# A change to a kernel

A Trainium2 kernel in Tile. Each change is traced through the code before it is run; then its result is given, and at the end why.

## The inputs

From the reference program:

~~~python
D_MODEL = 2048
BATCH = 1
SEQ = 256
DEPTH = 1
N_META = 16
LN_EPS = 1e-5
ALPHA = (2 * DEPTH) ** 0.25
BETA = (8 * DEPTH) ** -0.25
POOL_WINDOWS = (2, 4, 8, 16)
N_POOL_GROUPS = len(POOL_WINDOWS)
POOL_GROUP_DIM = D_MODEL // 8
POOL_WIDTH = N_POOL_GROUPS * POOL_GROUP_DIM
SSD_HEAD_DIM = 64
SSD_WIDTH = 3 * D_MODEL // 2
SSD_HEADS = SSD_WIDTH // SSD_HEAD_DIM
SSD_GROUPS = 8
SSD_STATE = 128
CONV_K = 4
CHUNK = 128
DT_MIN = 0.001
DT_MAX = 0.1
CONV_DIM = SSD_WIDTH + 2 * SSD_GROUPS * SSD_STATE
MIX_WIDTH = POOL_WIDTH + SSD_WIDTH
IN_WIDTH = POOL_WIDTH + SSD_WIDTH + CONV_DIM + SSD_HEADS
PEER_HEADS = 8
PEER_NKEYS = 128
PEER_EXPERTS = PEER_NKEYS * PEER_NKEYS
PEER_TOPK = 16
PEER_QDIM = 256
PEER_BLOCK = 256
kernel_name = "hymba_pool_ssd_peer_deepnorm"
_first_inputs = setup_inputs
_narrow_inputs = setup_inputs
~~~

The reference program's inputs, by name, type and shape:

~~~text
x: float32 [1, 256, 2048]
meta_tokens: float32 [16, 2048]
ln_in_g: float32 [2048]
ln_in_b: float32 [2048]
w_in: float32 [1, 2048, 9264]
pool_w: float32 [1, 4, 256, 256]
pool_scale: float32 [1, 1024]
conv_w: float32 [1, 4, 5120]
conv_b: float32 [1, 5120]
dt_bias: float32 [1, 48]
A_log: float32 [1, 48]
D_skip: float32 [1, 48]
ssd_norm_g: float32 [1, 3072]
w_out: float32 [1, 4096, 2048]
ln1_g: float32 [1, 2048]
ln1_b: float32 [1, 2048]
peer_wq: float32 [1, 2048, 2048]
peer_keys: float32 [1, 2, 128, 128]
peer_u: float32 [1, 16384, 2048]
peer_v: float32 [1, 16384, 2048]
ln2_g: float32 [1, 2048]
ln2_b: float32 [1, 2048]
~~~

## The kernel

This version passes the check below. Parts that the changes do not touch are left out, as marked.

~~~python
import math
from contextlib import ExitStack
import numpy as np
import concourse.bass as bass
import concourse.tile as tile
from concourse import mybir
from concourse.masks import make_identity
from concourse._compat import with_exitstack
F32 = mybir.dt.float32
F32R = mybir.dt.float32r
F16 = mybir.dt.float16
U32 = mybir.dt.uint32
AF = mybir.ActivationFunctionType
ALU = mybir.AluOpType
AX = mybir.AxisListType
PSUM = bass.MemoryType.PSUM
DRAM = bass.MemoryType.DRAM
P = 128
NMETA = 16
NL1 = 3
NLB = 4
NDB = 2
HALF = {1: (64, P - NDB, 52, 12, 39), 0: (0, 64, 53, 13, 40)}
ROW = 257
DB = {h: HALF[h][2] * P for h in HALF}
T = 256
L = NMETA + T
D = 2048
KC = D // P
EPS = 1e-5
ALPHA = 2.0 ** 0.25
NH = 48
NG = 8
RH = 6
NEG = -3.0e38
GSC = 16384.0
# ... lines 37 to 39 left out
def tile_layer(ctx: ExitStack, tc: tile.TileContext, x, meta, pk, pk48, w_in, w_dt, w_pool,
# ... lines 41 to 43 left out
    const = ctx.enter_context(tc.tile_pool(name="const", bufs=1))
    wst = ctx.enter_context(tc.tile_pool(name="wst", bufs=3))
    psp = ctx.enter_context(tc.tile_pool(name="psp", bufs=8, space=PSUM))
    dram = ctx.enter_context(tc.tile_pool(name="dram", bufs=1, space=DRAM))
    def ps_tile(name):
        return psp.tile([P, 512], F32, tag="ps", name=name)
    AHEAD = 3
    RT_TICKS = 3
    W_ORDER = [w_dt[kh] for kh in range(2)]
    W_ORDER += [w_in[j, kh] for j in range(72) for kh in range(2)]
    W_ORDER += [w_out[k * P:(k + 1) * P, dh * 1024:(dh + 1) * 1024] for dh in range(2) for k in range(32)]
    W_ORDER += [wq[j, kh] for j in range(16) for kh in range(2)]
    W_ORDER += [u[b, kh] for b in range(P) for kh in range(2)]
    def slot_blocks(half, end):
        _, _, n, s, e = HALF[half]
        a, ab, b = list(range(s)), list(range(s, e)), list(range(e, n))
        late = b[len(b) - end:]
        rest = a + b[:len(b) - end]
        seq = []
        while ab or rest:
            if ab:
                seq.append((ab.pop(0), (0, 1)))
            if rest:
                k = rest.pop(0)
                seq.append((k, (0,) if k < s else (1,)))
        return [(half, k, tts) for k, tts in seq] + [(half, k, (1,)) for k in late]
    V_BLOCKS = [("d", b, (0, 1)) for b in range(P - NDB, P)] + slot_blocks(1, 0) + slot_blocks(0, NLB)
    LOOP_AT = NDB + HALF[1][2]
    for i, (what, b, _) in enumerate(V_BLOCKS):
        for dh in range(2):
            W_ORDER.append(v[b * P:(b + 1) * P, dh * 1024:(dh + 1) * 1024] if what == "d" else (i, dh))
    issued = []
    used = [0]
    held = {}
    def next_unit():
        while len(issued) < min(used[0] + 1 + AHEAD, len(W_ORDER)):
# ... lines 80 to 84 left out
            else:
                n = src.shape[-1]
                raw = wst.tile([P, 1024], F32, tag="raw", name="raw", bufs=3)
                nc.sync.dma_start(raw[:, :n], src)
            wh = wp.tile([P, 1024], F32R, tag="wh", name="wh", bufs=wb)
            wl = wp.tile([P, 1024], F32R, tag="wl", name="wl", bufs=wb)
# ... lines 91 to 97 left out
    side = []
    def tick(n=1):
        while n and side:
            try:
                next(side[0])
                n -= 1
            except StopIteration:
                side.pop(0)
    def drain():
        tick(1 << 30)
    def split(dh, dl, src):
        act.copy(dh, src)
        dve.tensor_sub(dl, src, dh.bitcast(F32))
    ident = const.tile([P, P], F32, name="ident")
    make_identity(nc, ident)
    mixs = ExitStack()
    mixp = mixs.enter_context(tc.tile_pool(name="mixp", bufs=1))
    pkt = mixp.tile([P, C_END], F32, name="pkt")
    pool.dma_start(pkt, pk)
    pkh = const.tile([NH, 2], F32, name="pkh")
    pool.dma_start(pkh, pk48)
    eps_t = const.tile([P, 1], F32, name="eps_t")
    dve.memset(eps_t, EPS)
    mv_in = const.tile([P, 2, 2], F32, name="mv_in")
    rs_in = const.tile([P, 2], F32, name="rs_in")
    def col(base, i):
        return pkt[:, base + i:base + i + 1]
    def rstd_of(dst, var, n=P, scale=1.0):
        act.activation(dst, var, AF.Sqrt, bias=eps_t[:n], scale=scale)
        dve.reciprocal(dst, dst)
    def split(dh, dl, src):
        act.copy(dh, src)
        dve.tensor_sub(dl, src, dh.bitcast(F32))
    def normed_T(dh, dl, k, ps, n, gbase, bbase, bp):
        full = bp.tile([P, L], F32, tag="full", name="full", bufs=3)
        if k % 2:
            act.activation(full[:, :n], ps[:, :n], AF.Identity, bias=col(bbase, k), scale=col(gbase, k))
            act.copy(dh, full[:, :n])
        else:
            act.activation(dh, ps[:, :n], AF.Identity, bias=col(bbase, k), scale=col(gbase, k))
            dve.tensor_scalar(full[:, :n], ps[:, :n], col(gbase, k), col(bbase, k), ALU.mult, ALU.add)
        dve.tensor_sub(dl, full[:, :n], dh.bitcast(F32))
    mixH = mixp.tile([P, 32, T], F32R, name="mixH")
    mixL = mixp.tile([P, 32, T], F32R, name="mixL")
    front = ExitStack()
    hTp = front.enter_context(tc.tile_pool(name="hTp", bufs=1))
    hTH = hTp.tile([P, KC, L], F32R, name="hTH")
    hTL = hTp.tile([P, KC, L], F32R, name="hTL")
    with tc.tile_pool(name="ln0", bufs=1) as lp:
        xm = lp.tile([NMETA, D], F32, name="xm")
        xmq = lp.tile([NMETA, D], F32, name="xmq")
        xs = [lp.tile([P, D], F32, name=f"x0_{i}") for i in range(2)]
        st = lp.tile([P, 2, 4, 6], F32, name="st")
        sm = lp.tile([NMETA, 4], F32, name="sm")
        nb = lp.tile([P, 2], F32, name="nb")
# ... lines 153 to 158 left out
        act.activation(xmq, xm, AF.Identity, accum_out=sm[:, 0:1])
# ... lines 160 to 186 left out
    sp = front.enter_context(tc.tile_pool(name="ssd", bufs=2, reuse_waits="tile"))
    mask = sp.tile([P, 416], F32, name="mask", bufs=1)
    pool.memset(mask, 1.0)
    for c0, n, base in ((0, 256, 16), (256, 144, 0), (400, 16, 0)):
        pool.affine_select(mask[:, c0:c0 + n], mask[:, c0:c0 + n], [[1, n]], ALU.is_ge, 0.0,
                           base=base, channel_multiplier=-1)
    ones = sp.tile([P, L], F32, name="ones", bufs=1)
    pool.memset(ones, 1.0)
    def mm_unit(ps, xh, xl, kh, m, n, t0=0):
        wh, wl = next_unit()
        for w, xx, first, last in ((wh, xh, kh == 0, False), (wh, xl, False, False), (wl, xh, False, kh == 1)):
            for k in range(8):
                pe.matmul(ps[:m, :n], w[:, k * m:(k + 1) * m], xx[:, kh * 8 + k, t0:],
                          start=first and k == 0, stop=last and k == 7)
    def proj(t0, m=P):
        ps = ps_tile("psj")
        for kh in range(2):
            mm_unit(ps, hTH, hTL, kh, m, L - t0, t0)
            tick()
        return ps
    dtT = sp.tile([NH, L], F32, name="dtT", bufs=1)
    cT = sp.tile([NH, L], F32, name="cT", bufs=1)
    cdt = sp.tile([P, 3, 2, NH], F32, name="cdt", bufs=1)
    cd = dram.tile([NH, L], F32, name="cd")
    STILE = ((0, P), (P, P), (2 * P, NMETA))
    def dt_steps(ps):
        t0, t1, t2, t3 = (sp.tile([NH, L], F32, tag="y", name="dtt", bufs=4) for _ in range(4))
# ... lines 214 to 217 left out
        a = sp.tile([NH, 1], F32, name="a48", bufs=1)
# ... lines 219 to 236 left out
    def dt_nat_steps():
        for i, (s0, n) in enumerate(STILE):
            pt = ps_tile("pt")
            pe.transpose(pt[:n, 0:NH], cT[:, s0:s0 + n], ident[:NH, :NH])
            pe.transpose(pt[:n, NH:2 * NH], dtT[:, s0:s0 + n], ident[:NH, :NH])
            dve.tensor_copy(cdt[:n, i].rearrange("p a b -> p (a b)"), pt[:n, :2 * NH])
            yield
    def pool_in(gi):
        w = 2 << gi
        t0 = (NMETA + 1 - w) // 2 * 2
        m0, n = NMETA - t0, L - t0
        pooled = []
        for cc in range(2):
            ps = proj(t0)
            pt = sp.tile([P, L], F32, tag="acc", name="pp", bufs=3)
# ... lines 252 to 254 left out
            for j in range(gi + 1):
                s2 = sp.tile([P, L], F32, tag="pw", name="pw", bufs=2)
# ... lines 257 to 259 left out
            po = sp.tile([P, T], F32, tag="po", name="po", bufs=4)
# ... lines 261 to 263 left out
    def pool_steps(gi, pooled):
        wp = sp.tile([P, 2, 256], F32, tag="wp", name="wp", bufs=1)
        pool.dma_start(wp, w_pool[gi])
        yield
        for dc in range(2):
# ... lines 269 to 272 left out
            mt = sp.tile([P, T], F32, tag="mt", name="mt")
# ... lines 274 to 276 left out
    def conv(ch, t0, tag, bufs):
        ps = proj(t0)
        n = L - t0
        acc = sp.tile([P, L], F32, tag="acc", name="acc", bufs=3)
        act.activation(acc[:, :n], ps[:, :n], AF.Identity, bias=col(C_CB, ch), scale=col(C_CW, 4 * ch + 3))
        for j in (1, 2, 3):
            dve.scalar_tensor_tensor(acc[:, j:n], ps[:, :n - j], col(C_CW, 4 * ch + 3 - j), acc[:, j:n],
                                     ALU.mult, ALU.add)
        d0 = 0 if t0 == 0 else NMETA - t0
        o = sp.tile([P, n - d0], F32, tag=tag, name=tag, bufs=bufs)
        act.activation(o, acc[:, d0:n], AF.Silu)
        return o
    def group_steps(g, bT, cc, xT, zs):
        clb = sp.tile([P, RH, L], F32, tag="clb", name="clb", bufs=1)
        pool.dma_start(clb, cd[g * RH:(g + 1) * RH, :].partition_broadcast(P))
        ps = ps_tile("pcb")
# ... lines 293 to 295 left out
        cb = sp.tile([P, 416], F32, tag="cb", name="cb")
# ... lines 297 to 300 left out
        for i, (s0, n) in enumerate(STILE):
# ... lines 302 to 304 left out
            xi = sp.tile([n, 3 * P], F32, tag=f"xd{i}", name=f"xd{i}", bufs=2 if i < 2 else 1)
# ... lines 306 to 312 left out
        def decay(j):
            e = sp.tile([P, 2, 400], F32, tag="e", name="e", bufs=2)
            ec = sp.tile([NMETA, 2, 16], F32, tag="ec", name="ec")
# ... lines 316 to 327 left out
        def weigh(j):
            e, ec = es[j]
            dve.tensor_mul(e, e, cb[:, None, :400].to_broadcast([P, 2, 400]))
            dve.tensor_mul(ec, ec, cb[:NMETA, None, 400:].to_broadcast([NMETA, 2, 16]))
# ... lines 332 to 335 left out
        for j in range(3):
# ... lines 337 to 341 left out
            py = ps_tile("py")
# ... lines 343 to 347 left out
            y = sp.tile([P, L], F32, tag="y", name="y", bufs=4)[:, :T]
            dve.scalar_tensor_tensor(y, xT[j][:, NMETA:], col(C_DS, 3 * g + j), py[:, :T], ALU.mult, ALU.add)
            dve.tensor_mul(y, y, zs[j])
            sq = sp.tile([P, T], F32, tag="sq", name="sq")
# ... lines 352 to 361 left out
        rt = sp.tile([P, T], F32, tag="rt", name="rt", bufs=1)
# ... lines 363 to 365 left out
        for j in range(3):
            m = 8 + 3 * g + j
            mt = sp.tile([P, T], F32, tag="mt", name="mt")
# ... lines 369 to 371 left out
    ps = ps_tile("psj")
# ... lines 373 to 379 left out
    for g in range(NG):
# ... lines 381 to 385 left out
        for j in range(3):
            pz = proj(NMETA)
            z = sp.tile([P, T], F32, tag="zs", name="zs", bufs=4)
            act.activation(z, pz[:, :T], AF.Silu)
            zs.append(z)
    h1d = dram.tile([2, P, D], F32, name="h1d")
    def hold(first, n, hp):
        for i in range(first, first + n):
            held[i] = (hp, n)
    def wide_pass(units, lhs, po, body=None, LAST=3):
        def mms(i, cols, ops):
            mh, ml, wh, wl = ops
            for mm, w, first, last in ((mh, wh, i == 0, False), (ml, wh, False, False),
                                       (mh, wl, False, i == len(units) - 1)):
                for tt, n in cols:
                    pe.matmul(po[tt][n], mm[:, tt * P:(tt + 1) * P], w[:, n * 512:(n + 1) * 512],
                              start=first, stop=last)
        late = []
# ... lines 404 to 422 left out
    def w_out_body(i):
        tick()
        if i == 20:
            drain()
            front.close()
            lp = ln1.enter_context(tc.tile_pool(name="ln1", bufs=1, reuse_waits="tile"))
            lnp.append(lp)
            gb = [lp.tile([P, D], F32, tag=f"gb{q}", name=f"gb{q}") for q in range(2)]
            for q in range(2):
                pool.dma_start(gb[q], ln_nat[q:q + 1, :].partition_broadcast(P))
            for tt in range(2):
                h = lp.tile([P, D], F32, tag=f"h{tt}", name=f"h{tt}")
# ... lines 435 to 439 left out
                sts.append(lp.tile([P, 4, 6], F32, name=f"sts{tt}"))
            for q in range(2):
                gb1.append(lp.tile([P, D], F32, tag=f"gb{q}", name=f"g1b{q}"))
# ... lines 443 to 445 left out
    def w_out_body1(i):
        if i == 0:
            h1ps.append(ctx.enter_context(tc.tile_pool(name="h1p", bufs=1, side="right", reuse_waits="tile")))
            h1ps.append(h1ps[0].tile([P, KC, T], F32R, tag="h1H", name="h1H"))
            h1ps.append(h1ps[0].tile([P, KC, T], F32R, tag="h1L", name="h1L"))
            lw = lws.enter_context(tc.tile_pool(name="lw", bufs=1, side="right", reuse_waits="tile"))
            hold(2 + 144 + 64 - NL1, NL1, lw)
    for dh in range(2):
        po = [[ps_tile("pso") for _ in range(2)] for _ in range(2)]
        wp = wide_pass(range(32), lambda k: (mixH[:, k], mixL[:, k]), po, w_out_body if dh == 0 else w_out_body1,
                  LAST=0 if dh == 0 else NL1)
        for tt in range(2):
# ... lines 458 to 465 left out
    h1p, h1H, h1L = h1ps
    mv = lp.tile([P, 2, 2], F32, name="mv1")
    rs = lp.tile([P, 2], F32, name="rs1")
    nb1 = lp.tile([P, 2], F32, name="nb1")
    for tt in range(2):
# ... lines 471 to 482 left out
        ps = ps_tile("pst1")
        for tt in range(2):
            pe.transpose(ps[:, tt * P:(tt + 1) * P], hs[tt][:, k * P:(k + 1) * P], ident)
        normed_T(h1H[:, k], h1L[:, k], k, ps, T, C_L1G, C_L1B, lp)
    a_half = [None, None]
    def nat_steps():
        for tt in range(2):
            pool.tensor_mul(hs[tt], hs[tt], gb1[0])
            yield
            pool.tensor_add(hs[tt], hs[tt], gb1[1])
            pool.dma_start(h1d[tt], hs[tt])
            yield
    def u_block(b):
        ps = ps_tile("psu")
        for kh in range(2):
            mm_unit(ps, h1H, h1L, kh, P, T)
        if b < 64:
            act.activation(a_half[0][:, b, :T], ps[:, :T], AF.Gelu)
        else:
            act.activation(ps[:, :T], ps[:, :T], AF.Gelu)
            g = a_half[1][:, b - 64, :T]
            dve.tensor_mul(g if b < P - NDB else a_dense[:, b - (P - NDB)], g, ps[:, :T])
    acd = {h: dram.tile([DB[h] + 64 * P, ROW], F32, name=f"acd{h}") for h in HALF}
    counts = [None, None]
    pos = [None, None]
    bounds = [None, None]
    def number(half):
        pool.iota(a_half[half].bitcast(U32)[:, :, T], [[P, 64]], base=half * 64 * P, channel_multiplier=1)
    def slot_steps(half):
        lo, hi, nblk, s, e = HALF[half]
        n = hi - lo
        cnt = counts[half][:, :2 * 64].rearrange("p (t i) -> p t i", i=64)[:, :, :n]
        f = ohp.tile([P, 2, 64], F32, tag="o1", name="f", bufs=2)[:, :, :n]
        m = ohp.tile([P, 3, 64], F32, tag="o2", name="m", bufs=2)[:, :, :n]
        cs = ohp.tile([P, 3, 64], F32, tag="o2", name="cs", bufs=2)[:, :, :n]
        den = ohp.tile([P, 64], F32, tag="o1", name="den", bufs=2)[:, :n]
        sm = slp.tile([P, 16], F32, tag="sm", name="slsm")
        ones_s = ohp.tile([P, P], F16, tag="oe", name="ones_s", bufs=2)
        tri = ohp.tile([P, P], F16, tag="oe", name="tri", bufs=2)
        pool.memset(ones_s, 1.0)
        pool.affine_select(tri, ones_s, [[1, P]], ALU.is_ge, 0.0, base=-1, channel_multiplier=-1)
        pool.iota(den, [[P, n]], base=DB[half], channel_multiplier=1, allow_small_or_imprecise_dtypes=True)
        dve.tensor_scalar(f, cnt, 1.0, None, ALU.min)
        dve.tensor_mul(m[:, 1], f[:, 0], f[:, 1])
        dve.tensor_sub(m[:, 0], f[:, 0], m[:, 1])
        dve.tensor_sub(m[:, 2], f[:, 1], m[:, 1])
        for c in range(3):
            dve.tensor_tensor_scan(cs[:, c], ones_s[:, :n], m[:, c], 0.0, ALU.mult, ALU.add)
        tot = slp.tile([P, 4], F16, tag="tot", name="tot")
        dve.tensor_copy(tot[:, 0:3], cs[:, :, n - 1])
        yield
        ps = ps_tile("psl")
        pe.matmul(ps[:, 0:3], tri, tot[:, 0:3], start=True, stop=True)
        pe.matmul(ps[:, 4:7], ones_s, tot[:, 0:3], start=True, stop=True)
        dve.tensor_copy(sm[:, 3:6], ps[:, 4:7])
        dve.tensor_add(sm[:, 4:5], sm[:, 4:5], sm[:, 3:4])
        dve.tensor_add(sm[:, 5:6], sm[:, 5:6], sm[:, 4:5])
        dve.tensor_scalar(sm[:, 8:11], ps[:, 0:3], 1.0, None, ALU.subtract)
        dve.tensor_add(sm[:, 9:11], sm[:, 9:11], sm[:, 3:5])
        dve.tensor_scalar(sm[:, 12:13], sm[:, 3:4], float(s * P), None, ALU.is_ge)
        for c, most in ((4, e), (5, nblk)):
            dve.scalar_tensor_tensor(sm[:, 12:13], sm[:, c:c + 1], float(most * P), sm[:, 12:13],
                                     ALU.is_le, ALU.mult)
        fits = sm[:, 12:13]
        bd = const.tile([1, 1], mybir.dt.int32, name=f"bound{half}")
        dve.tensor_scalar(bd, fits[0:1], float(-n), float(n), ALU.mult, ALU.add)
        bounds[half] = bd
        yield
        for c in range(3):
            dve.scalar_tensor_tensor(cs[:, c], cs[:, c], sm[:, 8 + c:9 + c], m[:, c], ALU.add, ALU.mult)
            if c:
                dve.tensor_add(cs[:, 0], cs[:, 0], cs[:, c])
                dve.tensor_add(m[:, 0], m[:, 0], m[:, c])
        dve.tensor_scalar(m[:, 0], m[:, 0], fits, None, ALU.mult)
        dve.tensor_sub(cs[:, 0], cs[:, 0], den)
        dve.tensor_mul(cs[:, 0], cs[:, 0], m[:, 0])
        dve.tensor_add(cs[:, 0], cs[:, 0], den)
        po = slp.tile([P, 64], U32, name=f"pos{half}", bufs=1)
        dve.tensor_copy(po[:, :n], cs[:, 0])
        pos[half] = po
        yield
    def scatter(half, b):
        i = pool.indirect_dma_start(
            out=acd[half][:, :], out_offset=bass.IndirectOffsetOnAxis(ap=pos[half][:, b:b + 1], axis=0),
            in_=a_half[half][:, b, :], in_offset=None)
        i = getattr(i, "ins", i)
        if b:
            tc.declare_no_dep(i, group=f"rows{half}", reason="rows of their own")
        tc.add_to_no_dep_group(f"rows{half}", i)
    def zero_steps():
        z = rp.tile([P, ROW], F32, name="zero")
        pool.memset(z, 0.0)
        yield
        per = 7
        for h in HALF:
            for k in range(0, DB[h] // P, per):
                n = min(per, DB[h] // P - k)
                pool.dma_start(acd[h][k * P:(k + n) * P, :].rearrange("(r p) c -> p r c", p=P),
                               z[:, None, :].to_broadcast([P, n, ROW]))
                yield
    def gate_steps(half):
        io = iota[:, half * 64:(half + 1) * 64]
        pg = None
        ohs = []
        for t0 in range(0, T + 4, 4):
            if t0 < T:
                o2 = ohp.tile([P, 4, P], F16, tag="o2", name="o2", bufs=2)
                oe = ohp.tile([P, 4, 64], F16, tag="oe", name="oe", bufs=2)
                o1 = ohp.tile([P, 4, 2, 64], F16, tag="o1", name="o1", bufs=2)
                i1, i2 = (it[:, t0:t0 + 4].unsqueeze(2) for it in iT)
                dve.tensor_tensor(o2, iota[:, None, :].to_broadcast([P, 4, P]), i2.to_broadcast([P, 4, P]),
                                  ALU.is_equal)
                dve.tensor_tensor(oe, io[:, None, :].to_broadcast([P, 4, 64]), i1.to_broadcast([P, 4, 64]),
                                  ALU.is_equal)
                (pool if half else dve).tensor_mul(o1, oe.unsqueeze(2).to_broadcast([P, 4, 2, 64]),
                               gT[:, t0:t0 + 4, :].unsqueeze(3).to_broadcast([P, 4, 2, 64]))
                ohs.append((o2, o1, oe))
            if t0 >= 4:
                o2, o1, oe = ohs.pop(0)
                s = t0 - 4
                if s == 0:
                    counts[half] = ps_tile("pcnt")
                if s % 8 == 0:
                    pg = ps_tile("pg")
                for j in range(4):
                    t = s + j
                    c = t // P * 64
                    pe.matmul(counts[half][:, c:c + 64], o2[:, j], oe[:, j], start=t % P == 0,
                              stop=t % P == P - 1)
                for j in range(4):
                    c = (s % 8 + j) * 64
                    for q in range(2):
                        pe.matmul(pg[:, c:c + 64], o2[:, j], o1[:, j, q], start=q == 0, stop=q == 1)
                if s % 8 == 4:
                    av = a_half[half][:, :, s - 4:s + 4].rearrange("p i t -> p t i")
                    pv = pg.rearrange("p (t i) -> p t i", i=64)
                    if half == 0:
                        dve.scalar_tensor_tensor(av, pv, 1.0 / GSC, av, ALU.mult, ALU.mult)
                    else:
                        act.activation(av, pv, AF.Copy, scale=1.0 / GSC)
            yield
    rps = ExitStack()
    ap1s = ExitStack()
    rp = rps.enter_context(tc.tile_pool(name="route", bufs=1, side="right", reuse_waits="tile"))
    kt = rp.tile([P, 2, P], F32, name="kt")
    pool.dma_start(kt, keys)
    qT = rp.tile([P, 16, T], F32, name="qT")
    r_i = [rp.tile([P, 2, P], F32, name=f"ri{i}") for i in range(2)]
    r_c = rp.tile([P, 2, P], F32, name="rc")
    iota = const.tile([P, P], F16, name="iota")
    pool.iota(iota, [[1, P]], base=0, channel_multiplier=0, allow_small_or_imprecise_dtypes=True)
    def route_steps(h):
        for tt in range(2):
            sc = rp.tile([P, 2, P], F32, tag="sc", name="sc", bufs=2)
# ... lines 637 to 642 left out
            vv = rp.tile([P, 2, 16], F32, tag="vv", name="vv", bufs=2)
            ii = rp.tile([P, 2, 16], U32, tag="ii", name="ii", bufs=2)
            fi = rp.tile([P, 2, 16], F32, tag="fi", name="fi", bufs=2)
            for i in range(2):
                wk = rp.tile([P, P], F32, tag="wk", name="wk", bufs=2)
# ... lines 648 to 654 left out
            cand = rp.tile([P, 16, 16], F32, tag="cand", name="cand", bufs=2)
# ... lines 656 to 658 left out
            cw = rp.tile([P, 256], F32, tag="cw", name="cw", bufs=1)
            ci = rp.tile([P, 16], U32, tag="ci", name="ci", bufs=2)
# ... lines 661 to 668 left out
            for i in range(2):
                pi = rp.tile([P, 16], U32, tag="pi", name="pi", bufs=2)
                pf = rp.tile([P, 16], F32, tag="pf", name="pf", bufs=2)
# ... lines 672 to 676 left out
                eq = rp.tile([P, 16, 16], F32, tag="eq", name="eq", bufs=2)
# ... lines 678 to 682 left out
    def softmax_steps():
        for tt in range(2):
            c3 = r_c[:, tt].rearrange("p (h k) -> p h k", k=16)
            mx = rp.tile([P, 8], F32, tag="mx", name="mx")
# ... lines 687 to 689 left out
            sm = rp.tile([P, 8], F32, tag="sm", name="sm")
# ... lines 691 to 700 left out
            gs = rp.tile([P, P], F32, tag="gs", name="gs")
# ... lines 702 to 706 left out
        ps = ps_tile("psq1")
# ... lines 708 to 719 left out
    ohp = ctx.enter_context(tc.tile_pool(name="ohp", bufs=3))
    slp = ctx.enter_context(tc.tile_pool(name="slots", bufs=1))
    a_dense = slp.tile([P, NDB, T], F32, name="a_dense")
    ap0s = ExitStack()
    ap0 = ap0s.enter_context(tc.tile_pool(name="ap0", bufs=1, reuse_waits="tile"))
    a_half[0] = ap0.tile([P, 64, ROW], F32, name="a0")
    number(0)
    iT = [ohp.tile([P, T], F16, name=f"iT{i}", bufs=1) for i in range(2)]
    gT = ohp.tile([P, T, 2], F16, name="gT", bufs=1)
    for b in range(64):
        u_block(b)
        if a_half[1] is None:
            tick(RT_TICKS)
            if not side:
                rps.close()
                ap1 = ap1s.enter_context(tc.tile_pool(name="ap1", bufs=1, side="right", reuse_waits="tile"))
                a_half[1] = ap1.tile([P, 64, ROW], F32, name="a1")
                number(1)
                side.append(gate_steps(1))
                side.append(slot_steps(1))
        else:
            tick(2)
    drain()
    side.append(gate_steps(0))
    for b in range(64, 128):
        u_block(b)
        if b < P - NDB:
            scatter(1, b - 64)
        tick()
    drain()
    side.append(slot_steps(0))
    drain()
    rrt = h1p.tile([P, 2, D], F32, tag="h1H", name="rr")
    rr = [rrt[:, tt] for tt in range(2)]
    v_scr = h1p.tile([P, 16, T], F32R, tag="h1L", name="v_scr")
    st2 = [ohp.tile([P, 4, 6], F32, name=f"st2{tt}", bufs=1) for tt in range(2)]
    for tt in range(2):
        pool.dma_start(rr[tt], h1d[tt])
    ap1s.close()
    vp = ctx.enter_context(tc.tile_pool(name="vp", bufs=1, side="right", reuse_waits="tile"))
    GA = 3
    got = {}
    acs = {}
    next_got = [NDB]
    def gathered(i):
        while next_got[0] < min(i + 1 + GA, len(V_BLOCKS)):
            k = next_got[0]
            if k >= LOOP_AT and not loop_near[0]:
                break
            half, blk, _ = V_BLOCKS[k]
            r0 = blk * P
            ac = vp.tile([P, ROW], F32, tag="ac", name="ac", bufs=GA + 5)
            nc.sync.dma_start(ac, acd[half][r0:r0 + P, :])
            raw = vp.tile([P, D], F32, tag="rawv", name="rawv", bufs=GA)
            pool.indirect_dma_start(
                out=raw, out_offset=None, in_=v[:, :],
                in_offset=bass.IndirectOffsetOnAxis(ap=ac.bitcast(U32)[:, T:T + 1], axis=0))
            acs[k], got[k] = ac, raw
            next_got[0] += 1
        return got[i]
    loop_near = [False]
    a_n = [0]
    def a_split(i):
        what, b, tts = V_BLOCKS[i]
        s = 2 * (a_n[0] % 8)
        a_n[0] += 1
        ah, al = v_scr[:, s], v_scr[:, s + 1]
        c = slice(tts[0] * P, (tts[-1] + 1) * P)
        src = a_dense[:, b - (P - NDB)] if what == "d" else acs[i]
        split(ah[:, c], al[:, c], src[:, c])
        return ah, al
    po = [[ps_tile("psv") for _ in range(4)] for _ in range(2)]
    begun = [0, 0]
    LATE = len(V_BLOCKS) - NLB
    def v_mms(tt, ns, dh, ops, last=False):
        ah, al, wh, wl = ops
        for mm, w, first, end in ((ah, wh, not begun[tt] & 1 << dh, False), (al, wh, False, False),
                                  (ah, wl, False, last)):
            for n in ns:
                c = (n - 2 * dh) * 512
                pe.matmul(po[tt][n], mm[:, tt * P:(tt + 1) * P], w[:, c:c + 512], start=first, stop=end)
        begun[tt] |= 1 << dh
    gb2 = []
    def v_dense():
        for half in (1, 0):
            first, last = HALF[half][:2]
            n = nc.values_load(bounds[half], min_val=0, max_val=last - first)
            with tc.For_i(0, n, 1) as i:
                ac = vp.tile([P, T], F32, tag="acl", name="acl")
                nc.sync.dma_start(ac, acd[half][bass.ds(i * P + DB[half], P), :T])
                ah, al = v_scr[:, 0], v_scr[:, 1]
                split(ah, al, ac)
                for dh in range(2):
                    raw = vp.tile([P, 1024], F32, tag="rawl", name="rawl")
                    wh = vp.tile([P, 1024], F32R, tag="whl", name="whl")
                    wl = vp.tile([P, 1024], F32R, tag="wll", name="wll")
                    nc.sync.dma_start(raw, v[bass.ds(i * P + first * P, P), dh * 1024:(dh + 1) * 1024])
                    split(wh, wl, raw)
                    for tt in range(2):
                        v_mms(tt, (2 * dh, 2 * dh + 1), dh, (ah, al, wh, wl))
    def add_in(tt, n):
        cs = slice(n * 512, (n + 1) * 512)
        dve.scalar_tensor_tensor(rr[tt][:, cs], rr[tt][:, cs], ALPHA, po[tt][n], ALU.mult, ALU.add)
        dve.bn_stats(st2[tt][:, n], rr[tt][:, cs])
    def norm_out(tt):
        mv = ohp.tile([P, 2], F32, name=f"mv2{tt}", bufs=1)
        rs = ohp.tile([P, 1], F32, name=f"rs2{tt}", bufs=1)
        dve.bn_aggr(mv, st2[tt])
        rstd_of(rs, mv[:, 1:2])
        nb = ohp.tile([P, 1], F32, name=f"nb2{tt}", bufs=1)
        dve.tensor_scalar(nb, mv[:, 0:1], rs, -1.0, ALU.mult, ALU.mult)
        for c in (3, 0, 1, 2):
            cs = slice(c * 512, (c + 1) * 512)
            if c == 3 or tt == 0:
                act.activation(rr[tt][:, cs], rr[tt][:, cs], AF.Identity, bias=nb, scale=rs)
                pool.tensor_mul(rr[tt][:, cs], rr[tt][:, cs], gb2[0][:, cs])
                pool.tensor_add(rr[tt][:, cs], rr[tt][:, cs], gb2[1][:, cs])
            else:
                dve.scalar_tensor_tensor(rr[tt][:, cs], rr[tt][:, cs], mv[:, 0:1], gb2[0][:, cs],
                                         ALU.subtract, ALU.mult)
                dve.scalar_tensor_tensor(rr[tt][:, cs], rr[tt][:, cs], rs, gb2[1][:, cs], ALU.mult, ALU.add)
            (act if c == 1 else nc.sync).dma_start(out[tt * P:(tt + 1) * P, cs], rr[tt][:, cs])
    late = []
    n_sc = 0
    last_a = max(i for i, (_, _, tts) in enumerate(V_BLOCKS) if 0 in tts)
    for i, (what, b, tts) in enumerate(V_BLOCKS):
        if i == LOOP_AT - 6:
            loop_near[0] = True
        if i == LOOP_AT:
            v_dense()
        if i == LOOP_AT + 2:
            ap0s.close()
            vl = ctx.enter_context(tc.tile_pool(name="vl", bufs=1, reuse_waits="tile"))
            hold(len(W_ORDER) - 2 * NLB, 2 * NLB, vl)
            for q in range(2):
                g2 = vl.tile([P, D], F32, name=f"g2{q}")
                pool.dma_start(g2, ln_nat[4 + q:5 + q, :].partition_broadcast(P))
                gb2.append(g2)
        ah, al = a_split(i) if what == "d" else (None, None)
        for dh in range(2):
# ... lines 860 to 863 left out
            if i < LATE:
                for tt in tts:
                    v_mms(tt, (2 * dh, 2 * dh + 1), dh, ops, tt == 0 and i == last_a)
            else:
                late.append((i, dh, ops))
        while n_sc < min(64, (i + 1) * 2):
            scatter(0, n_sc)
            n_sc += 1
# ... lines 872 to 876 left out
        for i, dh, ops in late:
# ... lines 878 to 893 left out
    def tiles(w, m):
        n = w.shape[1] // m
        return np.ascontiguousarray(w.reshape(2, 8, P, n, m).transpose(3, 0, 2, 1, 4).reshape(n, 2, P, 8 * m))
# ... lines 897 to 903 left out
        axis=1))
# ... lines 905 to 913 left out
_ORDER = ("x", "meta", "pk", "pk48", "w_in", "w_dt", "w_pool", "w_out", "wq", "keys", "u", "v", "ln_nat")
def kernel(**inputs):
# ... lines 916 to 920 left out
    args = [nc.dram_tensor(f"in_{n}", arrays[n].shape, mybir.dt.from_np(arrays[n].dtype), kind="ExternalInput").ap()
            for n in _ORDER]
    out = nc.dram_tensor("out", (T, D), F32, kind="ExternalOutput").ap()
# ... lines 924 to 928 left out
~~~

## The check

Each version is built for the chip and then run in the instruction-level simulator with its race detector on. The run must end, and the outputs must be finite and agree with the reference within bounds. A version can fail by a data race, a semaphore race, a deadlock, NaN or inf, wrong values, a read of memory that it has not written, or a refusal by the build. The simulator fills memory that was never written with NaN and refuses most reads of bytes that still belong to an earlier tile. Tile gives a tile its slot at its first write; tiles of one tag take their slots in the order in which the code first writes them, while other ready work may be reordered; a deadlock over slots is found when the kernel is built.

## Change 1, to the kernel above

~~~diff
--- before.py
+++ after.py
@@ -21,8 +21,13 @@
 NLB = 4
 NDB = 2
 HALF = {1: (64, P - NDB, 52, 12, 39), 0: (0, 64, 53, 13, 40)}
+TRIPS = 24
 ROW = 257
-DB = {h: HALF[h][2] * P for h in HALF}
+def rows_of(half):
+    lo, hi, n, s, e = HALF[half]
+    mid = TRIPS - (hi - lo - e)
+    end = TRIPS - (hi - lo - n + s + mid)
+    return hi - lo - s, mid, hi - lo + mid, end
 T = 256
 L = NMETA + T
 D = 2048
@@ -54,21 +59,18 @@
     W_ORDER += [w_out[k * P:(k + 1) * P, dh * 1024:(dh + 1) * 1024] for dh in range(2) for k in range(32)]
     W_ORDER += [wq[j, kh] for j in range(16) for kh in range(2)]
     W_ORDER += [u[b, kh] for b in range(P) for kh in range(2)]
-    def slot_blocks(half, end):
+    def slots_of(half):
         _, _, n, s, e = HALF[half]
-        a, ab, b = list(range(s)), list(range(s, e)), list(range(e, n))
-        late = b[len(b) - end:]
-        rest = a + b[:len(b) - end]
-        seq = []
-        while ab or rest:
-            if ab:
-                seq.append((ab.pop(0), (0, 1)))
-            if rest:
-                k = rest.pop(0)
-                seq.append((k, (0,) if k < s else (1,)))
-        return [(half, k, tts) for k, tts in seq] + [(half, k, (1,)) for k in late]
-    V_BLOCKS = [("d", b, (0, 1)) for b in range(P - NDB, P)] + slot_blocks(1, 0) + slot_blocks(0, NLB)
-    LOOP_AT = NDB + HALF[1][2]
+        _, _, top, _ = rows_of(half)
+        return ([(half, k, (0, 1)) for k in range(e - s)], [(half, k, (0,)) for k in range(top - s, top)],
+                [(half, k, (1,)) for k in range(e - s, n - s)])
+    def mixed(*lists):
+        at = [((k + 0.5) / len(one), w, one[k]) for w, one in enumerate(lists) for k in range(len(one))]
+        return [b for _, _, b in sorted(at, key=lambda z: z[:2])]
+    both, a_only, b_only = zip(slots_of(1), slots_of(0))
+    V_BLOCKS = [("d", b, (0, 1)) for b in range(P - NDB, P)] + mixed(both[0], a_only[0], b_only[0][:8])
+    LOOP_AT = len(V_BLOCKS)
+    V_BLOCKS += mixed(both[1], a_only[1], b_only[0][8:] + b_only[1][:-7]) + b_only[1][-7:]
     for i, (what, b, _) in enumerate(V_BLOCKS):
         for dh in range(2):
             W_ORDER.append(v[b * P:(b + 1) * P, dh * 1024:(dh + 1) * 1024] if what == "d" else (i, dh))
@@ -502,61 +504,73 @@
             act.activation(ps[:, :T], ps[:, :T], AF.Gelu)
             g = a_half[1][:, b - 64, :T]
             dve.tensor_mul(g if b < P - NDB else a_dense[:, b - (P - NDB)], g, ps[:, :T])
-    acd = {h: dram.tile([DB[h] + 64 * P, ROW], F32, name=f"acd{h}") for h in HALF}
-    counts = [None, None]
+    acd = {h: dram.tile([sum(rows_of(h)[2:]) * P, ROW], F32, name=f"acd{h}") for h in HALF}
     pos = [None, None]
-    bounds = [None, None]
+    n_sc = [0, 0]
+    flags = [None, None]
+    fit = [None, None]
+    bound = []
     def number(half):
         pool.iota(a_half[half].bitcast(U32)[:, :, T], [[P, 64]], base=half * 64 * P, channel_multiplier=1)
+    def flag_steps(half):
+        flags[half] = slp.tile([P, 2, 64], F32, tag="flags", name="flags")
+        for b in range(0, HALF[half][1] - HALF[half][0], 4):
+            ps = ps_tile("psf")
+            for i in range(b, min(b + 4, HALF[half][1] - HALF[half][0])):
+                for tt in range(2):
+                    act.activation(ps[:, :P], a_half[half][:, i, tt * P:(tt + 1) * P], AF.Abs,
+                                   accum_out=flags[half][:, tt, i:i + 1])
+            yield
     def slot_steps(half):
         lo, hi, nblk, s, e = HALF[half]
         n = hi - lo
-        cnt = counts[half][:, :2 * 64].rearrange("p (t i) -> p t i", i=64)[:, :, :n]
         f = ohp.tile([P, 2, 64], F32, tag="o1", name="f", bufs=2)[:, :, :n]
-        m = ohp.tile([P, 3, 64], F32, tag="o2", name="m", bufs=2)[:, :, :n]
-        cs = ohp.tile([P, 3, 64], F32, tag="o2", name="cs", bufs=2)[:, :, :n]
-        den = ohp.tile([P, 64], F32, tag="o1", name="den", bufs=2)[:, :n]
+        m = ohp.tile([P, 4, 64], F32, tag="o2", name="m", bufs=2)[:, :, :n]
+        cs = ohp.tile([P, 4, 64], F32, tag="o2", name="cs", bufs=2)[:, :, :n]
+        neg = ohp.tile([P, 64], F32, tag="o1", name="neg", bufs=2)[:, :n]
         sm = slp.tile([P, 16], F32, tag="sm", name="slsm")
         ones_s = ohp.tile([P, P], F16, tag="oe", name="ones_s", bufs=2)
         tri = ohp.tile([P, P], F16, tag="oe", name="tri", bufs=2)
         pool.memset(ones_s, 1.0)
         pool.affine_select(tri, ones_s, [[1, P]], ALU.is_ge, 0.0, base=-1, channel_multiplier=-1)
-        pool.iota(den, [[P, n]], base=DB[half], channel_multiplier=1, allow_small_or_imprecise_dtypes=True)
-        dve.tensor_scalar(f, cnt, 1.0, None, ALU.min)
+        dve.tensor_scalar(f, flags[half][:, :, :n], 0.0, None, ALU.is_gt)
+        yield
         dve.tensor_mul(m[:, 1], f[:, 0], f[:, 1])
         dve.tensor_sub(m[:, 0], f[:, 0], m[:, 1])
         dve.tensor_sub(m[:, 2], f[:, 1], m[:, 1])
-        for c in range(3):
+        dve.tensor_tensor(m[:, 3], f[:, 0], f[:, 1], ALU.max)
+        dve.tensor_scalar(m[:, 3], m[:, 3], -1.0, 1.0, ALU.mult, ALU.add)
+        for c in range(4):
             dve.tensor_tensor_scan(cs[:, c], ones_s[:, :n], m[:, c], 0.0, ALU.mult, ALU.add)
         tot = slp.tile([P, 4], F16, tag="tot", name="tot")
-        dve.tensor_copy(tot[:, 0:3], cs[:, :, n - 1])
+        dve.tensor_copy(tot, cs[:, :, n - 1])
         yield
         ps = ps_tile("psl")
-        pe.matmul(ps[:, 0:3], tri, tot[:, 0:3], start=True, stop=True)
-        pe.matmul(ps[:, 4:7], ones_s, tot[:, 0:3], start=True, stop=True)
-        dve.tensor_copy(sm[:, 3:6], ps[:, 4:7])
-        dve.tensor_add(sm[:, 4:5], sm[:, 4:5], sm[:, 3:4])
-        dve.tensor_add(sm[:, 5:6], sm[:, 5:6], sm[:, 4:5])
-        dve.tensor_scalar(sm[:, 8:11], ps[:, 0:3], 1.0, None, ALU.subtract)
-        dve.tensor_add(sm[:, 9:11], sm[:, 9:11], sm[:, 3:5])
-        dve.tensor_scalar(sm[:, 12:13], sm[:, 3:4], float(s * P), None, ALU.is_ge)
-        for c, most in ((4, e), (5, nblk)):
-            dve.scalar_tensor_tensor(sm[:, 12:13], sm[:, c:c + 1], float(most * P), sm[:, 12:13],
-                                     ALU.is_le, ALU.mult)
-        fits = sm[:, 12:13]
-        bd = const.tile([1, 1], mybir.dt.int32, name=f"bound{half}")
-        dve.tensor_scalar(bd, fits[0:1], float(-n), float(n), ALU.mult, ALU.add)
-        bounds[half] = bd
-        yield
-        for c in range(3):
+        pe.matmul(ps[:, 0:4], tri, tot, start=True, stop=True)
+        pe.matmul(ps[:, 4:8], ones_s, tot, start=True, stop=True)
+        dve.tensor_copy(sm[:, 4:7], ps[:, 4:7])
+        dve.tensor_scalar(sm[:, 8:12], ps[:, 0:4], 1.0, None, ALU.subtract)
+        for c in (4, 5):
+            dve.tensor_add(sm[:, c + 1:c + 2], sm[:, c + 1:c + 2], sm[:, c:c + 1])
+        dve.tensor_add(sm[:, 9:12], sm[:, 9:12], sm[:, 4:7])
+        fits = const.tile([P, 1], F32, name=f"fits{half}")
+        dve.tensor_scalar(fits, sm[:, 4:5], float(s * P), None, ALU.is_ge)
+        for c, most in ((5, e), (6, nblk)):
+            dve.scalar_tensor_tensor(fits, sm[:, c:c + 1], float(most * P), fits, ALU.is_le, ALU.mult)
+        fit[half] = fits
+        if fit[0] is not None and fit[1] is not None:
+            bd = const.tile([1, 1], mybir.dt.int32, name="bound")
+            dve.tensor_mul(fits, fit[0], fit[1])
+            dve.tensor_scalar(bd, fits[0:1], float(-TRIPS), float(TRIPS), ALU.mult, ALU.add)
+            bound.append(bd)
+        yield
+        for c in range(4):
             dve.scalar_tensor_tensor(cs[:, c], cs[:, c], sm[:, 8 + c:9 + c], m[:, c], ALU.add, ALU.mult)
             if c:
                 dve.tensor_add(cs[:, 0], cs[:, 0], cs[:, c])
-                dve.tensor_add(m[:, 0], m[:, 0], m[:, c])
-        dve.tensor_scalar(m[:, 0], m[:, 0], fits, None, ALU.mult)
-        dve.tensor_sub(cs[:, 0], cs[:, 0], den)
-        dve.tensor_mul(cs[:, 0], cs[:, 0], m[:, 0])
-        dve.tensor_add(cs[:, 0], cs[:, 0], den)
+        dve.tensor_scalar(cs[:, 0], cs[:, 0], float(-s * P), None, ALU.add)
+        dve.tensor_scalar(neg, cs[:, 0], 0.0, float(rows_of(half)[2] * P), ALU.is_lt, ALU.mult)
+        dve.tensor_add(cs[:, 0], cs[:, 0], neg)
         po = slp.tile([P, 64], U32, name=f"pos{half}", bufs=1)
         dve.tensor_copy(po[:, :n], cs[:, 0])
         pos[half] = po
@@ -569,23 +583,27 @@
         if b:
             tc.declare_no_dep(i, group=f"rows{half}", reason="rows of their own")
         tc.add_to_no_dep_group(f"rows{half}", i)
+    def scatter_steps(half):
+        for b in range(HALF[half][1] - HALF[half][0]):
+            scatter(half, b)
+            yield
     def zero_steps():
         z = rp.tile([P, ROW], F32, name="zero")
         pool.memset(z, 0.0)
         yield
-        per = 7
         for h in HALF:
-            for k in range(0, DB[h] // P, per):
-                n = min(per, DB[h] // P - k)
-                pool.dma_start(acd[h][k * P:(k + n) * P, :].rearrange("(r p) c -> p r c", p=P),
-                               z[:, None, :].to_broadcast([P, n, ROW]))
-                yield
+            none, mid, top, end = rows_of(h)
+            for k in [*range(none, none + mid), *range(top, top + end)]:
+                pool.dma_start(acd[h][k * P:(k + 1) * P, :], z)
+        yield
+    let_go = []
     def gate_steps(half):
         io = iota[:, half * 64:(half + 1) * 64]
         pg = None
         ohs = []
-        for t0 in range(0, T + 4, 4):
-            if t0 < T:
+        t0 = 0
+        while t0 < T or ohs:
+            if t0 < T and not (ohs and let_go):
                 o2 = ohp.tile([P, 4, P], F16, tag="o2", name="o2", bufs=2)
                 oe = ohp.tile([P, 4, 64], F16, tag="oe", name="oe", bufs=2)
                 o1 = ohp.tile([P, 4, 2, 64], F16, tag="o1", name="o1", bufs=2)
@@ -594,21 +612,14 @@
                                   ALU.is_equal)
                 dve.tensor_tensor(oe, io[:, None, :].to_broadcast([P, 4, 64]), i1.to_broadcast([P, 4, 64]),
                                   ALU.is_equal)
-                (pool if half else dve).tensor_mul(o1, oe.unsqueeze(2).to_broadcast([P, 4, 2, 64]),
-                               gT[:, t0:t0 + 4, :].unsqueeze(3).to_broadcast([P, 4, 2, 64]))
-                ohs.append((o2, o1, oe))
-            if t0 >= 4:
-                o2, o1, oe = ohs.pop(0)
-                s = t0 - 4
-                if s == 0:
-                    counts[half] = ps_tile("pcnt")
+                pool.tensor_mul(o1, oe.unsqueeze(2).to_broadcast([P, 4, 2, 64]),
+                                gT[:, t0:t0 + 4, :].unsqueeze(3).to_broadcast([P, 4, 2, 64]))
+                ohs.append((t0, o2, o1))
+                t0 += 4
+            if len(ohs) == 2 or t0 == T or let_go:
+                s, o2, o1 = ohs.pop(0)
                 if s % 8 == 0:
                     pg = ps_tile("pg")
-                for j in range(4):
-                    t = s + j
-                    c = t // P * 64
-                    pe.matmul(counts[half][:, c:c + 64], o2[:, j], oe[:, j], start=t % P == 0,
-                              stop=t % P == P - 1)
                 for j in range(4):
                     c = (s % 8 + j) * 64
                     for q in range(2):
@@ -620,6 +631,9 @@
                         dve.scalar_tensor_tensor(av, pv, 1.0 / GSC, av, ALU.mult, ALU.mult)
                     else:
                         act.activation(av, pv, AF.Copy, scale=1.0 / GSC)
+            if let_go and not ohs:
+                for _ in let_go.pop():
+                    pass
             yield
     rps = ExitStack()
     ap1s = ExitStack()
@@ -726,6 +740,7 @@
     number(0)
     iT = [ohp.tile([P, T], F16, name=f"iT{i}", bufs=1) for i in range(2)]
     gT = ohp.tile([P, T, 2], F16, name="gT", bufs=1)
+    GATE_STEPS = T // 4 + 1
     for b in range(64):
         u_block(b)
         if a_half[1] is None:
@@ -736,48 +751,64 @@
                 a_half[1] = ap1.tile([P, 64, ROW], F32, name="a1")
                 number(1)
                 side.append(gate_steps(1))
-                side.append(slot_steps(1))
+                left = GATE_STEPS
         else:
-            tick(2)
+            n = -(-left // max(62 - b, 1))
+            tick(n)
+            left -= n
     drain()
     side.append(gate_steps(0))
+    side.append(flag_steps(0))
+    side.append(slot_steps(0))
+    flags1 = flag_steps(1)
     for b in range(64, 128):
         u_block(b)
-        if b < P - NDB:
-            scatter(1, b - 64)
-        tick()
-    drain()
-    side.append(slot_steps(0))
-    drain()
+        if pos[1] is None:
+            if flags1 is not None and next(flags1, flags1) is flags1:
+                flags1 = None
+                let_go.append(slot_steps(1))
+        else:
+            for k in range(n_sc[1], min(n_sc[1] + 2, b - 64, P - NDB - 64)):
+                scatter(1, k)
+                n_sc[1] += 1
+        if pos[0] is None:
+            tick(2 if b % 3 == 1 or flags[0] is not None else 1)
+            if pos[0] is not None:
+                side.append(scatter_steps(0))
+        else:
+            tick(3)
+    if pos[0] is None:
+        drain()
+        side.append(scatter_steps(0))
+    for k in range(n_sc[1], P - NDB - 64):
+        scatter(1, k)
     rrt = h1p.tile([P, 2, D], F32, tag="h1H", name="rr")
     rr = [rrt[:, tt] for tt in range(2)]
     v_scr = h1p.tile([P, 16, T], F32R, tag="h1L", name="v_scr")
-    st2 = [ohp.tile([P, 4, 6], F32, name=f"st2{tt}", bufs=1) for tt in range(2)]
     for tt in range(2):
         pool.dma_start(rr[tt], h1d[tt])
     ap1s.close()
     vp = ctx.enter_context(tc.tile_pool(name="vp", bufs=1, side="right", reuse_waits="tile"))
+    st2 = [vp.tile([P, 4, 6], F32, name=f"st2{tt}", bufs=1) for tt in range(2)]
     GA = 3
     got = {}
     acs = {}
     next_got = [NDB]
     def gathered(i):
-        while next_got[0] < min(i + 1 + GA, len(V_BLOCKS)):
+        while next_got[0] < min(i + 1 + GA, near[0]):
             k = next_got[0]
-            if k >= LOOP_AT and not loop_near[0]:
-                break
             half, blk, _ = V_BLOCKS[k]
-            r0 = blk * P
-            ac = vp.tile([P, ROW], F32, tag="ac", name="ac", bufs=GA + 5)
-            nc.sync.dma_start(ac, acd[half][r0:r0 + P, :])
-            raw = vp.tile([P, D], F32, tag="rawv", name="rawv", bufs=GA)
-            pool.indirect_dma_start(
-                out=raw, out_offset=None, in_=v[:, :],
-                in_offset=bass.IndirectOffsetOnAxis(ap=ac.bitcast(U32)[:, T:T + 1], axis=0))
-            acs[k], got[k] = ac, raw
+            got[k], acs[k] = rows(acd[half][blk * P:(blk + 1) * P, :], "rawv", "ac", GA, GA + 4)
             next_got[0] += 1
         return got[i]
-    loop_near = [False]
+    def rows(src, rtag, atag, rb, ab):
+        ac = vp.tile([P, ROW], F32, tag=atag, name="ac", bufs=ab)
+        nc.sync.dma_start(ac, src)
+        raw = vp.tile([P, D], F32, tag=rtag, name=rtag, bufs=rb)
+        pool.indirect_dma_start(out=raw, out_offset=None, in_=v[:, :],
+                                in_offset=bass.IndirectOffsetOnAxis(ap=ac.bitcast(U32)[:, T:T + 1], axis=0))
+        return raw, ac
+    near = [len(V_BLOCKS)]
     a_n = [0]
     def a_split(i):
         what, b, tts = V_BLOCKS[i]
@@ -800,33 +831,30 @@
                 pe.matmul(po[tt][n], mm[:, tt * P:(tt + 1) * P], w[:, c:c + 512], start=first, stop=end)
         begun[tt] |= 1 << dh
     gb2 = []
-    def v_dense():
-        for half in (1, 0):
-            first, last = HALF[half][:2]
-            n = nc.values_load(bounds[half], min_val=0, max_val=last - first)
-            with tc.For_i(0, n, 1) as i:
-                ac = vp.tile([P, T], F32, tag="acl", name="acl")
-                nc.sync.dma_start(ac, acd[half][bass.ds(i * P + DB[half], P), :T])
-                ah, al = v_scr[:, 0], v_scr[:, 1]
-                split(ah, al, ac)
-                for dh in range(2):
-                    raw = vp.tile([P, 1024], F32, tag="rawl", name="rawl")
-                    wh = vp.tile([P, 1024], F32R, tag="whl", name="whl")
-                    wl = vp.tile([P, 1024], F32R, tag="wll", name="wll")
-                    nc.sync.dma_start(raw, v[bass.ds(i * P + first * P, P), dh * 1024:(dh + 1) * 1024])
-                    split(wh, wl, raw)
-                    for tt in range(2):
-                        v_mms(tt, (2 * dh, 2 * dh + 1), dh, (ah, al, wh, wl))
+    def v_rest():
+        n = nc.values_load(bound[0], min_val=0, max_val=TRIPS)
+        with tc.For_i(0, n, 1) as i:
+            for half in (1, 0):
+                _, _, nblk, s, e = HALF[half]
+                for tt, first in ((0, e - s), (1, nblk - s)):
+                    raw, ac = rows(acd[half][bass.ds(i * P + first * P, P), :], "rawl", "acl", 1, 1)
+                    ah, al = (v_scr[:, 2 * tt + q, tt * P:(tt + 1) * P] for q in range(2))
+                    split(ah, al, ac[:, tt * P:(tt + 1) * P])
+                    for dh in range(2):
+                        wh = vp.tile([P, 1024], F32R, tag="whl", name="whl")
+                        wl = vp.tile([P, 1024], F32R, tag="wll", name="wll")
+                        split(wh, wl, raw[:, dh * 1024:(dh + 1) * 1024])
+                        v_mms(tt, (2 * dh, 2 * dh + 1), dh, (v_scr[:, 2 * tt], v_scr[:, 2 * tt + 1], wh, wl))
     def add_in(tt, n):
         cs = slice(n * 512, (n + 1) * 512)
         dve.scalar_tensor_tensor(rr[tt][:, cs], rr[tt][:, cs], ALPHA, po[tt][n], ALU.mult, ALU.add)
         dve.bn_stats(st2[tt][:, n], rr[tt][:, cs])
     def norm_out(tt):
-        mv = ohp.tile([P, 2], F32, name=f"mv2{tt}", bufs=1)
-        rs = ohp.tile([P, 1], F32, name=f"rs2{tt}", bufs=1)
+        mv = vp.tile([P, 2], F32, name=f"mv2{tt}", bufs=1)
+        rs = vp.tile([P, 1], F32, name=f"rs2{tt}", bufs=1)
         dve.bn_aggr(mv, st2[tt])
         rstd_of(rs, mv[:, 1:2])
-        nb = ohp.tile([P, 1], F32, name=f"nb2{tt}", bufs=1)
+        nb = vp.tile([P, 1], F32, name=f"nb2{tt}", bufs=1)
         dve.tensor_scalar(nb, mv[:, 0:1], rs, -1.0, ALU.mult, ALU.mult)
         for c in (3, 0, 1, 2):
             cs = slice(c * 512, (c + 1) * 512)
@@ -838,15 +866,15 @@
                 dve.scalar_tensor_tensor(rr[tt][:, cs], rr[tt][:, cs], mv[:, 0:1], gb2[0][:, cs],
                                          ALU.subtract, ALU.mult)
                 dve.scalar_tensor_tensor(rr[tt][:, cs], rr[tt][:, cs], rs, gb2[1][:, cs], ALU.mult, ALU.add)
-            (act if c == 1 else nc.sync).dma_start(out[tt * P:(tt + 1) * P, cs], rr[tt][:, cs])
+            (act if c == 1 and tt else nc.sync).dma_start(out[tt * P:(tt + 1) * P, cs], rr[tt][:, cs])
     late = []
-    n_sc = 0
     last_a = max(i for i, (_, _, tts) in enumerate(V_BLOCKS) if 0 in tts)
     for i, (what, b, tts) in enumerate(V_BLOCKS):
-        if i == LOOP_AT - 6:
-            loop_near[0] = True
+        if i == LOOP_AT - 2:
+            near[0] = LOOP_AT + 2
         if i == LOOP_AT:
-            v_dense()
+            v_rest()
+            near[0] = len(V_BLOCKS)
         if i == LOOP_AT + 2:
             ap0s.close()
             vl = ctx.enter_context(tc.tile_pool(name="vl", bufs=1, reuse_waits="tile"))
@@ -866,9 +894,7 @@
                     v_mms(tt, (2 * dh, 2 * dh + 1), dh, ops, tt == 0 and i == last_a)
             else:
                 late.append((i, dh, ops))
-        while n_sc < min(64, (i + 1) * 2):
-            scatter(0, n_sc)
-            n_sc += 1
+        tick(3)
         if i == last_a:
             for n in range(4):
                 add_in(0, n)
~~~

### Trace

1. The diff in order.
- Header: `TRIPS = 24`, and `rows_of` replaces `DB`.
- Block list: `slots_of`, `mixed`, new `V_BLOCKS` and `LOOP_AT`.
- Middle: `acd` is resized. `counts` goes and `flag_steps` arrives (slp tag `flags`, bufs 1, PSUM `psf`). `slot_steps` has four classes (tags o1, o2, oe; `fits{half}` and `bound` in const). `scatter_steps` is new, `zero_steps` is shorter, and `gate_steps` gains `let_go`.
- Schedule of the u blocks: flags for half 1, scatters for both halves.
- Tail: `st2`, `mv2`, `rs2`, `nb2` move to vp. `rows` and `near` are new, `v_rest` replaces `v_dense`, `tick(3)` is called per V block, and one output DMA moves queue.

2. Row map. Half 1 (n=62, 52, 12, 39): mid = 24-23 = 1, end = 24-(10+12+1) = 1, giving (50, 1, 63, 1). Half 0 (64, 53, 13, 40): mid = 24-24 = 0, end = 24-(11+13) = 0, giving (51, 0, 64, 0). Both `acd` tensors hold 64 blocks. Ranks less s*P land in blocks 0..49 for half 1, and negative ones land in 51..62. Blocks 50 and 63 are zeroed by `range(50, 51)` and `range(63, 64)`. Half 0 fills 0..50 and 51..63. Every row is written, including index column T, where a zero names v row 0.

3. Does every (block, tt) get used exactly once when the loop runs? Half 1, tt=0: static 0..26 and 51..62, loop first = 27 with 24 trips, 27..50. tt=1: static 0..26 and 27..39, loop first = 40, 40..63. Half 0 gives tt=0: 0..26, 51..63, 27..50, and tt=1: 0..39, 40..63. The last trip reads rows up to (23+40+1)*128 = 8192, the tensor's end. When `fits` is 1, a-only >= s*P fills the top blocks with rows of class 0, class 0+1 ends by e, and class 2 by nblk, so the skipped pairs are zero. Complete both ways, but for half 1's block 63 with tt=0, which is zeroed.

4. Ranks. `tri` keeps f-p-1 >= 0, a strict prefix. `sm[8:12]` = prefix-1, `sm[4:7]` becomes the running totals t0, t0+t1, t0+t1+t2, and `sm[9:12]` adds them as offsets. All four classes are disjoint and cover each cell, so ranks are unique. The totals per partition are at most 64, exact in F16. The second `start=True` in the `psl` bank clears bits and not data (the Trainium skill's page on PSUM, zero regions), and nothing accumulates there.

5. Flags. Half 1 step j runs at b=64+j on blocks 4j..4j+3, some before `u_block` multiplies them. Would a flag be lost? The unmultiplied value is the gate, so its flag is a superset; an extra flagged zero is harmless. Half 0 is flagged after `gate_steps(0)`. Only columns `:n` are written and only `:n` are read. Abs sums of fp32 values cannot cancel. `Abs` is in every table set by the Trainium skill's ScalarE page, and ScalarE may write fp32 to PSUM.

6. `let_go`. Flags for half 1 take 16 steps, b=64..79; at b=80 the sentinel returns and `slot_steps(1)` is appended. In the tick at b=80 `gate_steps(0)` holds one pending pair: the build is skipped, the pair popped, `ohs` is empty, and the slot steps run whole. Do o1, o2, oe (bufs 2) jam? f, neg take o1; m, cs take o2; ones_s, tri take oe; all uses are emitted before the next gate tile. Sizes: m is 4*64*4 = 1024 B, same as o2's 4*128*2. `flags` with bufs 1: the half 1 reader is emitted at b=80, and the half 0 tile comes later. No cycle.

7. Tick counts. `gate_steps(0)`: 64 builds, one skip, one last pop, 66 ticks. Four ticks per three blocks give 64 by b=111, and b=112 makes 66. b=113 starts flags (16 ticks), then slots (4): 86 in all. From b=114 two per block reach 86 within b=123, where `pos[0]` is set. b=124..127 give 12 scatters. The other 52 take three per V block, finished at i=17. `fit[1]` is set at b=80, so `bound` gets its one entry in the half 0 run.

8. Do gathers precede their scatters in code? Half 1: scatters begin at b=81, two per block, bounded by k < b-64, so each follows its multiply; the trailing `for k` finishes any left before the gathers. Half 0: the first block is index 49. The printed bounds put prefetch a few blocks ahead (part of `next_unit` is left out), so about i=43, after i=17. `ap0s.close()` at i=51 and `ap1s.close()` also come after their last scatter.

9. Block list. First part 27+12+8 = 47, so `LOOP_AT` = 49; second 27+13+5+6+7 = 58; total 107 as before (2+52+53). The last seven are tt=1 only, so the four late ones suit the tail. `gathered`: index 2i+1 prefetches to block i+2, hence k up to i+5. ac live set is i..i+5, six of 7 slots. At i=46 that reaches k=51 before `near` shrinks to 51; `got` then already holds every index asked for before the loop. raw 51 takes raw 48's slot, whose second reader, unit 97, is issued at i=47, before the loop.

10. `v_rest`. `split` writes `v_scr[:, 2*tt+q, tt*P:(tt+1)*P]`, and `v_mms(tt, ...)` reads exactly `mm[:, tt*P:(tt+1)*P]`. `begun` has both bits for both tt from the dense blocks, so start is False and accumulation continues. Tags rawl, acl, whl, wll have one slot each, and every use ends before the next tile's write is needed. The indirect gather is on Pool and reads an SBUF index loaded by a tracked DMA.

11. PSUM: `po` takes all eight banks. Remaining side work in the V phase is `scatter_steps(0)` alone, using none. `gate_steps` no longer holds `pcnt`, so pressure falls.

12. Space. vp: ac 7*1056 = 7392, rawv 24576, rawl 8192, acl 1056, whl+wll 8192, small tiles 384: 49792. vl: 8*8192+16384 = 81920. Together 131712; ap0+ap1 is 2*65792 = 131584. Others: const 992 as printed, slp 2048+512+64+32+512 = 3168, ohp 7168, h1p 32768. wst depends on `wb`, partly left out; with 3 it is 36864. Sum 80960+131712 = 212672 against about 212,800 (about 208 KiB): little more than a hundred bytes spare. The `st2` move out of ohp pays for most of `flags`. It fits on these numbers, though hidden const tiles could matter.

13. Zero DMAs against scatters: different rows of the same tensor. The zero writes come in the routing phase, and `scatter(half, 0)` has no exemption. Later scatters share no row with them.

14. Weighing: no printed line gives a fault. The riskiest new access is the loop's read of `acd[1]` blocks 50 and 63, closed by `for k in [*range(none, none + mid), *range(top, top + end)]`. The residual risk is the SBUF total, with little more than a hundred bytes of margin. The forecast is a pass.

Verdict before the run: it passes the check (chance of passing: 77 in 100).

### Result

The version passed the check. It also gave the right result on a Trainium2 chip.

## Why change 1 passed

A near version deadlocked:

~~~text
DeadlockException: Deadlock detected!
Tile rr_19879 (needed by I-19881, InstDMACopy from kernel.py::783) is waiting for a slot of tag 'h1H' of pool 'h1p' (bufs=1); all of that tag's slots are held by h1H_6836.
Tile oe_15821 (needed by I-15824, InstTensorTensor from kernel.py::611) is waiting for a slot of tag 'oe' (without tag= or offset=, a tile's tag is its name) of pool 'ohp' (bufs=2); all of that tag's slots are held by ones_s_15815, tri_15816.
Tile cs_15812 (needed by I-15903, InstTensorScalarPtr from kernel.py::544) is waiting for a slot of tag 'o2' of pool 'ohp' (bufs=2); all of that tag's slots are held by m_15811, o2_15820.
[cut]
~~~

From that version to this one:

~~~diff
--- before.py
+++ after.py
@@ -597,10 +597,12 @@
                 pool.dma_start(acd[h][k * P:(k + 1) * P, :], z)
         yield
+    let_go = []
     def gate_steps(half):
         io = iota[:, half * 64:(half + 1) * 64]
         pg = None
         ohs = []
-        for t0 in range(0, T + 4, 4):
-            if t0 < T:
+        t0 = 0
+        while t0 < T or ohs:
+            if t0 < T and not (ohs and let_go):
                 o2 = ohp.tile([P, 4, P], F16, tag="o2", name="o2", bufs=2)
                 oe = ohp.tile([P, 4, 64], F16, tag="oe", name="oe", bufs=2)
@@ -613,8 +615,8 @@
                 pool.tensor_mul(o1, oe.unsqueeze(2).to_broadcast([P, 4, 2, 64]),
                                 gT[:, t0:t0 + 4, :].unsqueeze(3).to_broadcast([P, 4, 2, 64]))
-                ohs.append((o2, o1))
-            if t0 >= 4:
-                o2, o1 = ohs.pop(0)
-                s = t0 - 4
+                ohs.append((t0, o2, o1))
+                t0 += 4
+            if len(ohs) == 2 or t0 == T or let_go:
+                s, o2, o1 = ohs.pop(0)
                 if s % 8 == 0:
                     pg = ps_tile("pg")
@@ -630,4 +632,7 @@
                     else:
                         act.activation(av, pv, AF.Copy, scale=1.0 / GSC)
+            if let_go and not ohs:
+                for _ in let_go.pop():
+                    pass
             yield
     rps = ExitStack()
@@ -756,10 +761,11 @@
     side.append(flag_steps(0))
     side.append(slot_steps(0))
-    ranks = [flag_steps(1), slot_steps(1)]
+    flags1 = flag_steps(1)
     for b in range(64, 128):
         u_block(b)
         if pos[1] is None:
-            while ranks and next(ranks[0], ranks) is ranks:
-                ranks.pop(0)
+            if flags1 is not None and next(flags1, flags1) is flags1:
+                flags1 = None
+                let_go.append(slot_steps(1))
         else:
             for k in range(n_sc[1], min(n_sc[1] + 2, b - 64, P - NDB - 64)):
~~~

The easiest place to break is where `slot_steps(1)` shares tags `o1`, `o2` and `oe` (bufs=2 each) with the running `gate_steps(0)`.

In the near version `while ranks and next(ranks[0], ranks) is ranks` ran one slot step per u block, with gate ticks between. The message shows `ones_s_15815` and `tri_15816` holding both `oe` slots, and `m_15811` and `o2_15820` holding both `o2` slots. `cs_15812`, first written after a `yield`, waits for `o2_15820`. That tile is free only after matmuls that need `o1`, whose `tensor_mul` reads `oe_15821`. `oe_15821` waits for `ones_s`, which the scan into `cs` reads, and for `tri`, read after it. The last two links come from the code, and they close the cycle. `rr_19879` waiting on `h1H_6836` looks like a consequence.

Here `if t0 < T and not (ohs and let_go)` stops a new build, the pending pair is popped, and `for _ in let_go.pop(): pass` runs all slot steps with `ohs` empty. No gate tile is first written between `ones_s` and the last use of `cs`. The rule is the stated one: a slot is given at first write, in code order within a tag.

The trace in hindsight. The forecast was right, and step 6 decided it: "the pair popped, `ohs` is empty, and the slot steps run whole". Step 7's counts hold: 66 + 16 + 4 = 86 ticks.

Step 8 is one block early in "about i=43": by step 9's own i+5 rule, k=49 is reached at i=44, still after i=17.

Step 12 is false in "The st2 move out of ohp pays for most of `flags`". `st2` is 192 B against 512 B; with `mv2`, `rs2` and `nb2` it is 384 B, and all of it is counted again in vp, so it saves nothing in the 212672 B sum. That sum also rests on a guessed `wb` of 3.

Step 14 ranks the zeroed blocks as riskiest, while the near run points to step 6. The pass settles that space suffices.

To carry over. When a second generator takes tiles from tags that a suspended generator still uses, and the two can hold all of a tag's slots between them, check that no pending tile is held and that its steps run unbroken from its first write to its last read in those tags.
